# A change to a kernel

A Trainium2 kernel in raw Bass. Each change is traced through the code before it is run; then its result is given, and at the end why.

## The inputs

From the reference program:

~~~python
D_MODEL = 1024
BATCH = 1
SEQ = 128
DEPTH = 2
DEC_BATCH = 1
DEC_SEQ = 256
PAST_LEN = 128
GRID_W = 64
EPS = 1e-6
ATT_HEADS = 8
ATT_KV_HEADS = 2
HEAD_DIM = 64
ATT_GROUP = ATT_HEADS // ATT_KV_HEADS
ATT_W = ATT_HEADS * HEAD_DIM
KV_W = ATT_KV_HEADS * HEAD_DIM
ATT_COLS = ATT_W + 2 * KV_W
WINDOW = 128
BLK = 128
ROPE_BASE = 10000.0
RW_HEADS = 4
RW_HD = 64
RW_W = RW_HEADS * RW_HD
RW_W_RANK = 32
RW_A_RANK = 32
RW_G_RANK = 64
RW_COLS = 3 * RW_W + RW_W_RANK + RW_A_RANK + RW_G_RANK
RW_DECAY_SCALE = 0.606531
RW_GN_EPS = 64e-5
SSD_HEADS = 4
SSD_HD = 64
SSD_W = SSD_HEADS * SSD_HD
SSD_GROUPS = 2
SSD_STATE = 64
SSD_CONV_K = 3
SSD_CONV_DIM = SSD_W + 2 * SSD_GROUPS * SSD_STATE
SSD_CHUNK = 128
SSD_COLS = SSD_W + SSD_CONV_DIM + SSD_HEADS
IN_COLS = ATT_COLS + RW_COLS + SSD_COLS
MIX_W = ATT_W + RW_W + SSD_W
N_EXPERTS = 16
N_GROUPS = 4
EXP_PER_GROUP = N_EXPERTS // N_GROUPS
TOP_K = 2
D_FF = 256
MOE_BLK = 128
kernel_name = 'hybrid_diffusion_prefix_trunk_step'
~~~

The reference program's inputs, by name, type and shape:

~~~text
x_prompt: float32 [1, 128, 1024]
x_sample: float32 [1, 256, 1024]
cache_k: float32 [1, 2, 128, 2, 64]
cache_v: float32 [1, 2, 128, 2, 64]
state_rwkv: float32 [1, 2, 2, 4, 64, 64]
state_ssd: float32 [1, 2, 2, 4, 64, 64]
c: float32 [1, 1024]
c_ctx: float32 [1024]
w_mod: float32 [2, 1024, 6144]
b_mod: float32 [2, 6144]
norm1_w: float32 [2, 1024]
norm2_w: float32 [2, 1024]
w_in: float32 [2, 1024, 2436]
w_out: float32 [2, 1024, 1024]
q_norm_w: float32 [2, 64]
k_norm_w: float32 [2, 64]
attn_sink: float32 [2, 8]
rw_mu: float32 [2, 2, 896]
rw_w0: float32 [2, 2, 256]
rw_w_up: float32 [2, 2, 32, 256]
rw_a0: float32 [2, 2, 256]
rw_a_up: float32 [2, 2, 32, 256]
rw_g_up: float32 [2, 64, 256]
rw_k_k: float32 [2, 256]
rw_k_a: float32 [2, 256]
rw_r_k: float32 [2, 4, 64]
rw_ln_w: float32 [2, 256]
rw_ln_b: float32 [2, 256]
ssd_conv_w: float32 [2, 3, 512]
ssd_conv_b: float32 [2, 512]
ssd_dt_bias: float32 [2, 2, 4]
ssd_a_log: float32 [2, 2, 4]
ssd_d: float32 [2, 4]
ssd_norm_w: float32 [2, 256]
router_w: float32 [1024, 16]
router_bias: float32 [16]
exp_gate: float32 [2, 16, 1024, 256]
exp_up: float32 [2, 16, 1024, 256]
exp_down: float32 [2, 16, 256, 1024]
~~~

## The kernel

This version passes the check below. Parts that the changes do not touch are left out, as marked.

~~~python
import concourse.bass as bass
from concourse import mybir
from contextlib import ExitStack
DEPTH = 2
P = 128
D = 1024
KT = D // P
TILES = 3
COL = [0, P + 1, 2 * P + 1]
W = 3 * P + 1
LAT = COL[1]
TILE_COLUMNS = [(0, LAT), (LAT, COL[2]), (COL[2], W)]
# ... lines 13 to 23 left out
EXPERTS = 16
# ... lines 25 to 27 left out
SLOT = 64
HELD = 4
STORED = EXPERTS - HELD
BLOCKS = (TILES * P * TOP_K - EXPERTS) // SLOT + EXPERTS
MORE = BLOCKS - EXPERTS
MOST = (TILES * P - 1) // SLOT
ITEM = 2048
GATHERED = 4
# ... lines 36 to 38 left out
SLOTS = 5
MOD_CHUNKS = 12
MOD_PLACES = ["start", "norm1", "sc0", "sc2", "pv1", "pv2", "rw", "rw2", "rw3", "ssd", "gate", "norm2", "rows", "held", "tail"]
MOD_AT = {(0, "start"): 1, (0, "norm1"): 3, (0, "sc0"): 1, (0, "sc2"): 1, (0, "pv1"): 1, (0, "pv2"): 1,
          (0, "rw"): 1, (0, "rw2"): 1, (0, "rw3"): 1, (0, "ssd"): 1, (0, "gate"): 1, (0, "norm2"): 1, (0, "tail"): 1,
          (1, "norm1"): 1, (1, "sc0"): 1, (1, "sc2"): 1, (1, "pv1"): 1, (1, "pv2"): 1, (1, "rw"): 1,
          (1, "rw3"): 1, (1, "ssd"): 1, (1, "gate"): 1}
AFTER_U = {2: ["lora0", "lora1"], 3: ["lora2", "lora3"], 4: ["key_squares"], 6: ["rw_values"], 8: ["bonus"],
           12: ["qk_squares"], 13: ["v_columns"], 15: ["rotation"], 18: ["dt_sums"]}
def modulation_schedule():
    queue = [(l, c) for l in range(DEPTH) for c in range(MOD_CHUNKS)]
    out = {}
    for l in range(DEPTH):
# ... lines 52 to 56 left out
MOD_SCHEDULE = modulation_schedule()
def modulation_steps(l, place):
    out, pending = [], []
    for at in [(m, x) for m in range(DEPTH) for x in MOD_PLACES]:
        steps = [("modT", *chunk) for chunk in pending]
        pending = []
        for chunk in MOD_SCHEDULE[at]:
            steps.append(("mod", *chunk))
            steps += [("modT", *x) for x in pending]
            pending = [chunk]
# ... lines 67 to 76 left out
CHUNKS = 2 * TILES
# ... lines 78 to 82 left out
def batch_of(q, d):
    return RW_BATCHES.index((chunk_of(q, d) // 2, d))
def recurrence(q):
# ... lines 86 to 89 left out
    return out[:-2] + out[-1:] if q == CHUNKS - 1 else out
# ... lines 91 to 130 left out
    return out, at
LAYER_COLS, LAYER_N = columns([
    ("qw", 1), ("kw", 1), ("sink", 8), ("mu0", 7), ("mu1", 7),
    ("w0", 4), ("a0", 4), ("kk", 2), ("ka", 2), ("rk", 2), ("lnw", 2), ("lnb", 2), ("cw", 12), ("cb", 4),
# ... lines 135 to 145 stand in the diff
OUT_AHEAD, RW_FEATURES, SSD_FEATURES = 4, 4, 6
HELD_STEPS = [("gu", 12), ("gu", 13), ("hT", 12), ("xb", 14), ("down", 12), ("gu", 14), ("hT", 13), ("xb", 15),
              ("down", 13), ("early", 0), ("hT", 14), ("early", 1), ("down", 14), ("gu", 15), ("early", 2), ("hT", 15),
              ("down", 15)]
TURNED_BY_ACT = (14, 15)
def psum_plan():
    plan = []
    def g(consumer, *key):
        plan.append((key, consumer))
    def fill(l, place):
        for step in modulation_steps(l, place):
            g("a" if step[0] == "mod" else "v", *step)
    for l in range(DEPTH):
# ... lines 159 to 274 left out
        fill(l, "gate")
        g("a", "yms", l)
# ... lines 277 to 295 left out
        for b in range(STORED):
# ... lines 297 to 302 left out
            if b + 2 >= GATHERED:
# ... lines 304 to 328 left out
def weight_stream(plan):
    out = []
    for key, _ in plan:
        kind, l, rest = key[0], key[1], key[2:]
        if kind == "mod":
            out += [(("fixed", l, 2 * rest[0] + i), key) for i in range(2)]
        elif kind == "u" and rest[0] % 2 == 0:
            out.append((("fixed", l, MOD_ITEMS + rest[0] // 2), ("u", l, rest[0] + 1)))
        elif kind == "out" and rest[0] % 2 == 0 and rest[1] == 0:
            out.append((("fixed", l, MOD_ITEMS + IN_ITEMS + rest[0] // 2), ("out", l, rest[0] + 1, 1)))
        elif kind == "gu":
            out += [(("expert", l, rest[0], i), key) for i in range(2)]
        elif kind == "down":
            out.append((("expert", l, rest[0], 2), key))
    return out
KEPT = 2
U_HOMES, ARENA_HOMES = 3, 5
HOMES = [("ring", i) for i in range(SLOTS)] + [("u", i) for i in range(U_HOMES)] \
# ... lines 347 to 352 stand in the diff
    home, before, count, early = [], [], [], set()
    was_lent = False
    for n, (where, _) in enumerate(stream):
        kind = where[0]
        wide = kind == "expert" and where[2] < EXPERTS
        key = stream[n][1]
        at = order_of[key[:3] + (0,) if key[0] == "out" else key]
        lent = [l for l in range(DEPTH) if order_of["sc", l, 0, 0] < at <= order_of["out", l, 3, 0]]
        if lent and n and not was_lent:
            for i in range(KEPT, SLOTS):
                last[i] = None
        was_lent = bool(lent)
        if n and wide and stream[n - 1][0][0] != "expert":
            for i in range(SLOTS, len(HOMES)):
                last[i] = None
        used = lambda i: (-1, i) if last[i] is None else (order_of[stream[last[i]][1]], last[i])
        extra = [i for i in range(SLOTS, len(HOMES)) if wide and last[i] is None]
        if kind == "expert" and not wide:
            i = MORE_HOMES[where[2] % 2 * EXPERT_ITEMS + where[3]]
        elif wide and where[2] >= STORED - CLEAR:
            i = min((i for i in range(len(HOMES)) if i not in MORE_HOMES or where[2] >= STORED and HOMES[i][0] != "u"),
# ... lines 374 to 379 stand in the diff
            count.append((where[2] - EXPERTS) // 2 + 1)
        else:
            number[i] += 1
            count.append(number[i])
# ... lines 384 to 389 left out
    for n, (where, _) in enumerate(stream):
        if n not in early:
            loads.append(n)
        after = []
        nxt = stream[n + 1][0] if n + 1 < len(stream) else None
        if where[0] == "fixed" and where[2] == MOD_ITEMS + IN_ITEMS + OUT_ITEMS - 1:
            l, after = where[1], ["u", "arena"]
        if nxt is not None and nxt[0] == "expert" and where[0] == "fixed":
            l, after = nxt[1], after + ["sq", "hT"]
        loads += [m for m in sorted(early) if after and stream[m][0][1] == l and HOMES[home[m]][0] in after]
    def free_at(n):
        if before[n] is not None:
            return order_of[stream[before[n]][1]]
        l = stream[n][0][1]
        return order_of[{"ring": ("yms", l), "sq": ("ms", l, 2, 1), "hT": ("hm", l, TILES - 1, 1)}[HOMES[home[n]][0]]]
    for l in range(DEPTH):
        first = [n for n in loads if stream[n][0][:2] == ("expert", l) and
                 (HOMES[home[n]][0] in ("sq", "hT", "ring") if before[n] is None else stream[before[n]][0][0] == "fixed")]
        at = sorted(loads.index(n) for n in first)
        assert at == list(range(at[0], at[0] + len(at)))
        loads[at[0]:at[0] + len(at)] = sorted(first, key=lambda n: (free_at(n), n))
        more = [n for n in loads if stream[n][0][:2] == ("expert", l) and stream[n][0][2] >= EXPERTS]
        loads = [n for n in loads if n not in more]
        at = loads.index(next(n for n in loads if stream[n][0] == ("expert", l, STORED, 0)))
        loads[at:at] = more
    assert sorted(loads) == list(range(len(stream)))
    return home, before, count, loads
def program(nc, a):
# ... lines 418 to 422 left out
    with ctx:
        def sb(name, n):
            return ctx.enter_context(nc.sbuf_tensor("sb_" + name, [P, n], fp32))
        def sem(name):
            return ctx.enter_context(nc.semaphore(name))
# ... lines 428 to 431 left out
        ring = sb("ring", SLOTS * ITEM)
# ... lines 433 to 442 left out
        consts = sb("consts", CONST_N)
        cond = sb("cond", 16)
        scond = shaped(sb("scond", KT * 32)[:, :], KT, 32)
        mod = shaped(sb("mod", 96)[:, :], 48, 2)
# ... lines 447 to 451 left out
        AREN = 14390
        arena = sb("arena", AREN)
        state_rw = [shaped(sb(f"state_rw{l}", 256)[:, :], 4, 64) for l in range(DEPTH)]
        state_ssd = [shaped(sb(f"state_ssd{l}", 256)[:, :], 4, 64) for l in range(DEPTH)]
        new_k = [sb(f"new_k{l}", P) for l in range(DEPTH)]
        new_v = [sb(f"new_v{l}", P) for l in range(DEPTH)]
        rows = ctx.enter_context(nc.sbuf_tensor("sb_rows", [P, 2 * TILES], mybir.dt.uint32))
        block_expert = ctx.enter_context(
            nc.sbuf_tensor("sb_block_expert", [P, MORE + 1], mybir.dt.int32))
        x_slots = nc.dram_tensor("x_slots", (BLOCKS * SLOT, D), fp32, kind="Internal").ap()
        y_slots = nc.dram_tensor("y_slots", (BLOCKS * SLOT, D), fp32, kind="Internal").ap()
# ... lines 463 to 478 left out
        rw = [arena, 0, AREN]
# ... lines 480 to 484 left out
        S = [[carve(rw, 4, 64) for _ in range(2)] for _ in range(2)]
        S_kept = carve(rw, 4, 64)
        decay_half = carve(rw, 4, CHUNKS)
        half_total = carve(rw, 4, CHUNKS)
        decay_step = carve(rw, 4, CHUNKS)
# ... lines 490 to 493 left out
        scratch = [arena, rw[1], AREN]
# ... lines 495 to 499 left out
        lent = [ring, KEPT * ITEM, SLOTS * ITEM]
        probs = [carve(scratch, 8, 3 * P), carve(lent, 8, 3 * P)]
        diag = [carve(lent, 8, P) for _ in range(2)]
# ... lines 503 to 509 left out
        rw2 = [arena, reuse, AREN]
        tail = [u_flat, 0, 13 * (W + 2)]
        spare = [tmp, 0, 2 * W]
        g4 = [carve(rw2, 4, 4, 64) for _ in RW_BATCHES]
# ... lines 514 to 522 left out
        power = [carve(tail, 2, 4, 64) for _ in range(2)]
        x_sol = carve(tail, 4, 64)
        inv = [carve(tail, 4, 64) for _ in range(2)]
        invT = [carve(tail, 4, 64) for _ in RW_BATCHES]
        cross = [carve(spare, 4, 64) for _ in range(2)]
        r_values = [carve(tail, 4, 64) for _ in range(CHUNKS)]
        ar = shaped(hT_flat, 2, 2, 2, W)
        kb = shaped(sq_flat, 2, 2, 2, W)
        ss = [ring, KEPT * ITEM, SLOTS * ITEM]
# ... lines 532 to 536 left out
        ss = [arena, rw2[1], AREN]
# ... lines 538 to 541 left out
        ss = [arena, reuse, reuse + 2 * 1024]
        xdt = carve(ss, TILES, 2, 4, 64)
        ss = [arena, reuse + 2 * 1024, reuse + 6 * 1024]
# ... lines 545 to 547 left out
        mo = [arena, 0, AREN]
        rt = carve(mo, 24, 48)
        cmp = carve(mo, MORE, EXPERTS)
# ... lines 551 to 554 left out
        hidT = [carve(mo, P) for _ in range(2)]
        xb = [x[:, ITEM:ITEM + D] for x in (sq_flat, hT_flat)]
        xbT = carve(mo, GATHERED, KT, SLOT)
        ye = [carve(mo_tmp, 512), carve(mo, 512)]
        arena_homes = [carve(mo, ITEM) for _ in range(ARENA_HOMES)]
# ... lines 560 to 562 left out
        home_at = [ring[:, i * ITEM:(i + 1) * ITEM] for i in range(SLOTS)] + u_homes + arena_homes \
# ... lines 564 to 567 left out
        picks_2 = carve(mo2, TILES, GATHERED * SLOT)
        picks = carve(mo2, TILES, GATHERED * SLOT)
# ... lines 570 to 572 left out
        share_tm = carve(at_o, TILES, HELD, 2, SLOT)
        share_2 = carve(at_o, HELD, 2, SLOT)
        at_o = [o_flat, 0, KT * W]
        held = [carve(at_o, 512) for _ in range(HELD)]
        logits = tmp[0:32 * TILES, W:W + P]
        def C(name, rows=slice(0, P)):
            lo, hi = CONST_COLS[name]
            return consts[rows, lo:hi]
# ... lines 581 to 592 left out
        stream = weight_stream(plan)
        home, item_before, item_count, load_order = homes_of(stream, plan)
        index = {key: n for n, (key, _) in enumerate(plan)}
        read_no = {}
        count = {"a": 0, "v": 0}
        for key, consumer in plan:
            count[consumer] += 1
            read_no[key] = count[consumer]
# ... lines 601 to 604 left out
        def open_bank(pe, *key):
            n = index[key]
            assert n == opened[0], (key, plan[opened[0]])
# ... lines 608 to 612 left out
        def bank_ahead(pe, *key):
            old, consumer = plan[index[key] - 8]
            pe.wait_ge(psum_read[consumer], read_no[old])
            return banks[index[key] % 8]
        def filled(eng, *key):
            eng.wait_ge(psum_filled, index[key] + 1)
            return banks[index[key] % 8]
        def read(*key):
            consumer = plan[index[key]][1]
            released[consumer] += 1
            assert read_no[key] == released[consumer], key
            return psum_read[consumer]
        def taken(eng, *key):
            eng.wait_ge(psum_read[plan[index[key]][1]], read_no[key])
        def blocks_used(eng, l):
            eng.wait_ge(blocks_ready, l + 1)
            return eng.value_load(block_expert[0:1, MORE:MORE + 1], min_val=0, max_val=BLOCKS)
        def block_groups(l, b):
            return index["gu", l, b], index["down", l, BLOCKS - 1] + 1
        def reads_before(consumer, n):
            return sum(c == consumer for _, c in plan[:n])
        def skip_reads(eng, consumer, l, b):
            first, end = block_groups(l, b)
            before = reads_before(consumer, first)
            n = reads_before(consumer, end) - before
            if n:
                eng.wait_ge(psum_read[consumer], before)
                eng.nop().then_inc(psum_read[consumer], n)
        item_ready = [sem(f"weights_ready_{name}{i}") for name, i in HOMES]
        consts_loaded = sem("consts_loaded")
        cond_loaded = sem("cond_loaded")
        x_loaded = sem("x_loaded")
        small_loaded = sem("small_loaded")
        out_written = sem("out_written")
        y_out_written = sem("y_out_written")
        gaps_cleared = sem("gaps_cleared")
# ... lines 649 to 686 left out
        gated_sq_ready = sem("gated_sq_ready")
# ... lines 688 to 699 left out
        more_xb_loaded = [[sem(f"xb_loaded_{l}_{b}") for b in range(EXPERTS, BLOCKS)] for l in range(DEPTH)]
        more_ready = [[sem(f"more_weights_ready_{l}_{i}") for i in range(2 * EXPERT_ITEMS)] for l in range(DEPTH)]
        share_ready = sem("share_ready")
        y_written = [sem(f"y_written{i}") for i in range(2)]
        more_y_written = [[sem(f"y_written_{l}_{b}") for b in range(EXPERTS, BLOCKS)] for l in range(DEPTH)]
        def block_before(b, n=1):
            order = list(range(STORED)) + list(range(EXPERTS, BLOCKS)) + list(range(STORED, EXPERTS))
            return order[order.index(b) - n]
        def blocks_done(b):
            order = list(range(STORED)) + list(range(EXPERTS, BLOCKS)) + list(range(STORED, EXPERTS))
            return order.index(b) + 1
        def tokens_at(b):
            half = slice(0, SLOT) if b < EXPERTS else slice(SLOT, 2 * SLOT)
            return xb[b % 2][half, :], half
        def turned_at(b):
            return xbT[:, b % GATHERED if b < EXPERTS else GATHERED - 2 + b % 2, :, :]
# ... lines 716 to 724 left out
        block = ctx.enter_context(nc.Block())
        @block.sync
        def _(sp):
            sp.dma_start(cond[:, :], a["cond"][:, :]).then_inc(cond_loaded, 16)
            def home_free(l, n):
# ... lines 730 to 740 stand in the diff
                elif name == "hT":
                    filled(sp, "hm", l, TILES - 1, 1)
            def stage_of(n):
                return int(index[stream[n][1]] > index["yt", 0, TILES - 1, 1])
            def load_item(l, n, src):
                home_free(l, n)
                sp.dma_start(home_at[home[n]], src).then_inc(item_ready[home[n]], 16)
            def load_more(l, b, used):
                if b == BLOCKS:
                    return
                items = [n for n, (where, _) in enumerate(stream) if where[:3] == ("expert", l, b)]
                with sp.If(used > b):
                    expert = sp.value_load(block_expert[0:1, b - EXPERTS:b - EXPERTS + 1], min_val=0,
                                           max_val=EXPERTS - 1)
                    for j, n in enumerate(items):
                        home_free(l, n)
                        sp.dma_start(home_at[home[n]], a["weights"]
                                     [bass.ds(expert * EXPERT_ITEMS + (l * LAYER_ITEMS + DENSE_ITEMS + j), 1)]
                                     .rearrange("a p n -> (a p) n")).then_inc(more_ready[l][b % 2 * EXPERT_ITEMS + j], 16)
                    load_more(l, b + 1, used)
            for m, n in enumerate(load_order):
# ... lines 762 to 771 stand in the diff
                    b, j = where[2:]
                    if (b, j) == (5, 0) and l < DEPTH - 1:
                        sp.wait_ge(mix_ready, l + 1)
                        sp.dma_start(small[:, :], a["small"][l + 1]).then_inc(small_loaded, 16)
                    if b < EXPERTS:
                        load_item(l, n, a["weights"][l * LAYER_ITEMS + DENSE_ITEMS + b * EXPERT_ITEMS + j])
                    elif j == 0 and b == EXPERTS:
                        load_more(l, b, blocks_used(sp, l))
                else:
                    load_item(stage_of(n), n, a["weights"][l * LAYER_ITEMS + where[2]])
            for t, (lo, hi) in enumerate(TILE_COLUMNS):
                taken(sp, "yt", DEPTH - 1, t, 1)
                sp.dma_start(shaped(a["y"][:, :], KT, W)[:, :, lo:hi], xT[:, :, lo:hi]).then_inc(y_out_written, 16)
            sp.wait_ge(y_out_written, 16 * TILES)
        @block.gpsimd
        def _(pool):
            pool.wait_ge(zeros_set, 1)
            filled(pool, "u", 0, 3)
            pool.dma_start(x_slots.rearrange("(b p) c -> p b c", p=SLOT),
                           bc(o_flat[0:SLOT, 0:D], 1, BLOCKS)).then_inc(slots_cleared, 16)
            pool.dma_start(y_slots[STORED * SLOT:, :].rearrange("(b p) c -> p b c", p=SLOT),
                           bc(o_flat[0:SLOT, 0:D], 1, BLOCKS - STORED)).then_inc(slots_cleared, 16)
            for l in range(DEPTH):
# ... lines 795 to 814 left out
                def load_tokens(b):
                    if b >= EXPERTS + 2 or GATHERED + 2 <= b < EXPERTS:
                        taken(pool, "xb", l, b - 2)
                    loaded = xb_loaded[b % 2] if b < EXPERTS else more_xb_loaded[l][b - EXPERTS]
                    pool.dma_start(tokens_at(b)[0], x_slots[b * SLOT:(b + 1) * SLOT, :]).then_inc(loaded, 16)
                pool.wait_ge(scattered, 6 * 16 * (l + 1))
                for b in (GATHERED, GATHERED + 1, EXPERTS, EXPERTS + 1):
                    load_tokens(b)
                def store_block(b):
                    taken(pool, "down", l, b)
                    for k in range(2):
                        pool.dma_start(y_slots[b * SLOT:(b + 1) * SLOT, 512 * k:512 * k + 512],
                                       ye[b % 2][SLOT * k:SLOT * k + SLOT, :])\
                            .then_inc(more_y_written[l][b - EXPERTS], 16)
                for b in range(STORED):
                    if GATHERED + 2 <= b + 4 < EXPERTS:
# ... lines 831 to 855 left out
            pool.wait_ge(out_written, 16 * 4 * DEPTH)
        HALVES = (slice(0, 64), slice(64, P))
        @block.tensor
        def _(pe):
            items = [0]
            def next_item():
                n = items[0]
                where = stream[n][0]
                if where[0] == "expert" and where[2] >= EXPERTS:
                    ready = more_ready[where[1]][where[2] % 2 * EXPERT_ITEMS + where[3]]
# ... lines 866 to 870 left out
            def mm(out, lhsT, rhs, start=True, stop=True):
                return nc.tensor.matmul(out, lhsT, rhs, start=start, stop=stop, skip_group_check=True)
            def tr(out, in_, n=P):
                return nc.tensor.transpose(out, in_, C("ident")[0:n, 0:n])
            def keep_warm(bank, n):
                for _ in range(n):
                    mm(bank[:, 0:W], C("head"), C("restart"))
            def first_mean_square(l):
# ... lines 879 to 885 stand in the diff
                            pe.wait_ge(xsq_ready, KT * 3 * l + (t if l else k) + 1)
                        last = mm(bank[:, lo:hi], C("ones"), sq[:, k, lo:hi], k == 0, k == KT - 1)
                last.then_inc(psum_filled, 1)
                if l:
                    fill(l, "start")
                fill(l, "norm1")
            def second_mean_square(l, half):
                lo, hi = OUT_COLUMNS[half]
                bank = open_bank(pe, "ms", l, 2, half)
                for k in range(KT):
                    pe.wait_ge(xsq_ready, KT * (3 * l + 1 + half) + k + 1)
                    last = mm(bank[:, lo:hi], C("ones"), sq[:, k, lo:hi], k == 0, k == KT - 1)
# ... lines 898 to 904 left out
            def fill(l, place):
                for kind, ml, c in modulation_steps(l, place):
                    bank = open_bank(pe, kind, ml, c)
                    if kind == "mod":
                        if (ml, c) == (0, 0):
                            pe.wait_ge(cond_ready, 1)
                        for i in range(2):
                            item = shaped(next_item(), 4, 512)
                            for k in range(4):
                                for j in range(4):
                                    last = mm(bank[32 * j:32 * j + 32, 0:P], scond[:, 4 * i + k, :],
                                              item[:, k, j * P:(j + 1) * P], i + k == 0, i * k == 3)
                    else:
                        if (ml, c) == (0, 0):
                            pe.wait_ge(consts_loaded, 16)
                        taken(pe, "mod", ml, c)
                        last = tr(bank[:, 0:P], mod_rows[c % 2][:, 0:P])
                    last.then_inc(psum_filled, 1)
            def in_projection(l):
                for c in range(U_TILES):
                    if c % 2 == 0:
                        item = next_item()
# ... lines 927 to 932 left out
                                last = mm(bank[32 * j:32 * j + 32, 0:W], item[:, at + k * DT_PLACE:at + (k + 1) * DT_PLACE],
                                          hT[:, k, :], i == 0, i == 1)
                        last.then_inc(psum_filled, 1)
# ... lines 936 to 941 stand in the diff
                if step[:4] == "lora":
                    i = int(step[4])
                    parts = [("wl", (i // 2, i % 2), 0, 32), ("al", (i // 2, i % 2), 32, 64)]
                    if i < 2:
                        parts.append(("gg", (i,), 64, P))
                    banks_ = [open_bank(pe, name, l, *key) for name, key, _, _ in parts]
                    pe.wait_ge(lora_ready, l + 1)
                    for bank, (_, _, r0, r1) in zip(banks_, parts):
                        mm(bank[:, 0:W], Lp("lora", slice(r0, r1))[:, i * P:(i + 1) * P], mixed_lora[r0:r1, 0, :])\
                            .then_inc(psum_filled, 1)
                elif step == "key_squares":
                    for i in range(2):
                        bank = open_bank(pe, "kkn", l, i)
                        pe.wait_ge(kk_sq_ready, l + 1)
                        mm(bank[:, 0:W], C("head"), sq[:, i, :]).then_inc(psum_filled, 1)
# ... lines 957 to 963 left out
                elif step == "bonus":
                    for i in range(2):
                        bank = open_bank(pe, "bon", l, i)
                        pe.wait_ge(bonus_in_ready, l + 1)
                        mm(bank[:, 0:W], C("head"), sq[:, 2 + i, :]).then_inc(psum_filled, 1)
                elif step == "qk_squares":
                    for i in range(5):
                        bank = open_bank(pe, "qkms", l, i)
                        pe.wait_ge(qk_sq_ready, l + 1)
                        mm(bank[:, 0:W], C("head"), sq[:, i, :]).then_inc(psum_filled, 1)
# ... lines 974 to 983 left out
                elif step == "rotation":
                    for i in range(5):
                        bank = open_bank(pe, "rope", l, i)
                        pe.wait_ge(qn_ready, 5 * l + i + 1)
                        mm(bank[:, 0:2 * P], C("rot"), qn[:, i, LAT:W]).then_inc(psum_filled, 1)
            def attention(l):
                def att_scores(t):
# ... lines 991 to 1001 left out
                    for m in range(4):
                        banks_ = [open_bank(pe, "sc", l, t, 2 * m + g) for g in range(2)]
                        for swapped in ("", "_swapped"):
                            for g, side in enumerate(HALVES):
                                mm(banks_[g][:, band:band + P], C("ident" + swapped, side),
# ... lines 1007 to 1012 left out
                def att_values(t):
                    for g in range(2):
                        for b in range(key_tiles(t)):
                            bank = open_bank(pe, "pT", l, t, g, b)
                            if (t, g, b) == (0, 0, 0):
                                keep_warm(bank, 3)
# ... lines 1019 to 1288 left out
            def mixer_ends(l):
                ssd_output(l, 0)
                for i in range(2):
                    bank = open_bank(pe, "gnm", l, i)
                    pe.wait_ge(gn_in_ready, l + 1)
                    mm(bank[:, 0:W], C("head"), y_rw[:, i, :]).then_inc(psum_filled, 1)
                ssd_output(l, 1)
                for i in range(2):
                    bank = open_bank(pe, "gnv", l, i)
                    pe.wait_ge(gn_sq_ready, l + 1)
                    mm(bank[:, 0:W], C("head"), sq[:, i, :]).then_inc(psum_filled, 1)
# ... lines 1300 to 1325 left out
            def out_projection(l):
# ... lines 1327 to 1343 left out
                pe.wait_ge(gated_sq_ready, l + 1)
# ... lines 1345 to 1366 left out
            def moe(l):
# ... lines 1368 to 1390 left out
                mm(bank[:, 32:48], C("ones"), rt[:, 16, 0:16], False, True).then_inc(psum_filled, 1)
# ... lines 1392 to 1410 left out
                def transposed(b):
                    bank = open_bank(pe, "xb", l, b)
                    if b < EXPERTS:
                        each = (EXPERTS - GATHERED) // 2
                        pe.wait_ge(xb_loaded[b % 2], 16 * (l * each + (b - GATHERED) // 2 + 1))
# ... lines 1416 to 1455 left out
                def add_held(banks_, t, blocks, gathered_too):
                    if gathered_too:
                        pe.wait_ge(y_summed, TILES * l + t + 1)
                        for k, bank in enumerate(banks_):
                            for i in range(4):
                                c = (4 * k + i) * P
                                mm(bank[:, i * P:(i + 1) * P], y1[:, t, c:c + P], C("ident"), i == 0, False)
# ... lines 1463 to 1474 left out
                for b in range(STORED):
# ... lines 1476 to 1480 left out
                    if b + 2 >= GATHERED:
# ... lines 1482 to 1522 left out
            for l in range(DEPTH):
# ... lines 1524 to 1534 left out
        @block.scalar
        def _(act):
# ... lines 1537 to 1545 left out
            def inverse_root(out, n, eps, *key, cols=(0, W)):
                bank = filled(act, *key)
                link(f(out, bank[:, cols[0]:cols[1]], ACT.Ln, bias=C(eps), scale=1.0 / n))
                f(out, out, ACT.Exp, scale=-0.5).then_inc(read(*key), 1)
            def logarithms(out, n, eps, keys):
                for i, key in enumerate(keys):
                    bank = filled(act, *key)
                    last = f(out[:, i, :], bank[:, 0:W], ACT.Ln, bias=C(eps), scale=1.0 / n)
                    last.then_inc(read(*key), 1)
                taken(act, *keys[-1])
            def fill(l, place):
                for kind, ml, c in modulation_steps(l, place):
                    if kind == "modT":
                        continue
                    bank = filled(act, "mod", ml, c)
                    f(mod_rows[c % 2][:, 0:P], bank[:, 0:P], ACT.Copy).then_inc(read("mod", ml, c), 1)
            def first_norm(l):
                if l:
                    for t, (lo, hi) in enumerate(TILE_COLUMNS):
                        taken(act, "yt", l - 1, t, 1)
                        f(sq[:, :, lo:hi], xT[:, :, lo:hi], ACT.Square).then_inc(xsq_ready, KT - 2 if t == 2 else 1)
                    fill(l - 1, "tail")
                else:
                    act.wait_ge(consts_loaded, 16)
                    act.wait_ge(x_loaded, 16)
                    for k in range(KT):
                        f(sq[:, k, :], xT[:, k, :], ACT.Square).then_inc(xsq_ready, 1)
                inverse_root(tmp[:, 0:W], D, "eps", "ms", l, 1)
                if l:
                    fill(l, "start")
                fill(l, "norm1")
                shifts(KT * 3 * l, 0, SEGMENTS)
                nc.scalar.preload_act_table(ACT.Sigmoid)
            def second_norm(l):
                for half, (lo, hi) in enumerate(OUT_COLUMNS):
# ... lines 1581 to 1583 left out
                    inverse_root(tmp[:, lo:hi], D, "eps", "ms", l, 2, half, cols=(lo, hi))
# ... lines 1585 to 1588 left out
            def shifts(before, first, segments):
                for k in range(KT):
                    act.wait_ge(h_scaled, before + k + 1)
                    for g, lo, hi in segments:
                        last = f(hT[:, k, lo:hi], hT[:, k, lo:hi], ACT.Identity,
                                 bias=mod[:, first + k, g:g + 1])
# ... lines 1595 to 1600 stand in the diff
                        f(u[:, tile, 1:W + 1], bank[:, 0:W], ACT.Copy).then_inc(read("u", l, c), 1)
                    if c == 0:
                        act.wait_ge(lora_in_ready, l + 1)
                        f(mixed_lora[0:32, 0, :], mixed_lora[0:32, 0, :], ACT.Tanh)
# ... lines 1605 to 1613 left out
            def after_u(l, step):
# ... lines 1615 to 1625 left out
                elif step == "key_squares":
                    both = shaped(tmp[:, :], 2, W)
                    logarithms(both, 1, "eps_kk", [("kkn", l, i) for i in range(2)])
# ... lines 1629 to 1633 left out
                elif step == "qk_squares":
                    logarithms(qn, 64, "eps", [("qkms", l, i) for i in range(5)])
# ... lines 1636 to 1648 left out
            def attention(l):
# ... lines 1650 to 1669 left out
                def copies(t):
                    for g in range(2):
                        for b in range(key_tiles(t)):
                            if plan[index["pT", l, t, g, b]][1] == "a":
# ... lines 1674 to 1716 left out
            def rwkv_step(l, step, b):
# ... lines 1718 to 1721 left out
                def copy(out, *key):
                    bank = filled(act, *key)
                    n = out.shape[1] * out.shape[2]
                    f(out, shaped(bank[:, 0:n], out.shape[1], out.shape[2]), ACT.Copy).then_inc(read(*key), 1)
# ... lines 1726 to 1777 left out
            def moe(l):
# ... lines 1779 to 1790 left out
                def gate(b):
# ... lines 1792 to 1795 left out
                def copy_tokens(b):
                    bank = filled(act, "xb", l, b)
                    f(turned_at(b), shaped(bank[:, :], KT, SLOT), ACT.Copy).then_inc(read("xb", l, b), 1)
                def gathered(pair):
                    for k in range(2):
                        bank = filled(act, "xp", l, pair, k)
                        f(xbT[:, 2 * pair:2 * pair + 2, 4 * k:4 * k + 4, :].rearrange("p b c s -> p c b s"),
                          shaped(bank[:, :], 4, 2, SLOT), ACT.Copy).then_inc(read("xp", l, pair, k), 1)
                def store_block(b):
                    taken(act, "down", l, b)
                    for k in range(2):
                        act.dma_start(y_slots[b * SLOT:(b + 1) * SLOT, 512 * k:512 * k + 512],
                                      ye[b % 2][SLOT * k:SLOT * k + SLOT, :]).then_inc(y_written[b % 2], 16)
# ... lines 1809 to 1873 left out
        def _(dve):
# ... lines 1875 to 2313 left out
            def ssd_gate(l):
# ... lines 2315 to 2318 left out
                tt(sq[:, 2:4, :], y_ssd, y_ssd, ALU.mult).then_inc(gated_sq_ready, 1)
# ... lines 2320 to 2331 left out
            def routing(l):
# ... lines 2333 to 2374 left out
                ts(first, C("rank16"), -float(SLOT), float(EXPERTS * SLOT), ALU.mult, ALU.add)
                link(ts(from_0, C("rank16"), float(SLOT), -float(SLOT), ALU.mult, ALU.add))
                bank = filled(dve, "pos", l)
                ts(rt[:, 20, :], bank[:, 0:48], SLOT - 0.5, None, ALU.is_gt)
# ... lines 2379 to 2384 left out
                link(v.tensor_tensor_scan(ends, C("ones")[:, 0:16], nb, 0.0, ALU.mult, ALU.add))
                link(tt(more, ends, nb, ALU.subtract))
                link(stt(more, more, float(SLOT), from_0, ALU.mult, ALU.add))
# ... lines 2388 to 2394 left out
                def pick(pair):
                    s = slice(pair * P, (pair + 1) * P)
                    for t in range(TILES):
                        last = ts(picks_2[:, t, s], C("slot")[:, s], rt[:, 22, 3 + t:4 + t], None, ALU.is_equal)
                    link(last)
                    for t in range(TILES):
                        last = stt(picks[:, t, s], C("slot")[:, s], rt[:, 22, t:t + 1], picks_2[:, t, s],
# ... lines 2402 to 2404 left out
                link(tt(cmp, bc(ends, 1, MORE), bc(C("block"), 2, EXPERTS), ALU.is_le))
                link(v.tensor_reduce(rt[:, 23, 0:MORE], cmp, X, ALU.add))
                link(ts(rt[:, 23, 0:MORE], rt[:, 23, 0:MORE], float(EXPERTS - 1), None, ALU.min))
                ts(block_expert[:, MORE:MORE + 1], rt[:, 18, 31:32], float(EXPERTS), None, ALU.add)
                v.tensor_copy(block_expert[:, 0:MORE], rt[:, 23, 0:MORE]).then_inc(blocks_ready, 1)
# ... lines 2410 to 2418 left out
            def moe(l):
# ... lines 2420 to 2432 left out
                def shares(t):
                    slots = bc(shaped(C("slot"), HELD, SLOT), 2, 2)
                    row, w = rt[:, 22, 6:12], w12
                    if t == 0:
                        link(ts(row, rt[:, 22, 0:6], float(-STORED * SLOT), None, ALU.add))
# ... lines 2438 to 2472 left out
                def added(name, t):
                    for k in range(2):
                        bank = filled(dve, name, l, t, k)
                        for i in range(4):
                            n = 4 * k + i
                            out = xT[:, n, COL[t]:COL[t] + P]
                            last = stt(out, bank[:, i * P:(i + 1) * P], mod[:, 40 + n, min(t, 1):min(t, 1) + 1],
# ... lines 2480 to 2504 left out
            v.memset(scond, 0.0).then_inc(scond_cleared, 1)
            v.memset(u[:, :, 0:1], 0.0)
            v.memset(u[:, :, W + 1:W + 2], 0.0)
            v.memset(o_flat[:, :], 0.0).then_inc(zeros_set, 1)
            v.memset(cols[:, :], 0.0).then_inc(gaps_cleared, 1)
            dve.wait_ge(gaps_cleared, 1)
            dve.wait_ge(consts_loaded, 16)
            dve.wait_ge(x_loaded, 16)
            for l in range(DEPTH):
                if l == 0:
                    fill(l, "start")
                first_norm(l)
                dve.wait_ge(small_loaded, 16 * (l + 1))
# ... lines 2518 to 2520 left out
                    v.memset(o[:, :, P:LAT], 0.0)
                keep = cols[:, 0:7]
                link(tt(keep, Lp("mu0"), Lp("mu1"), ALU.add))
# ... lines 2524 to 2529 stand in the diff
                        v.tensor_copy(u[:, tile, 1:W + 1], bank[:, 0:W]).then_inc(read("u", l, c), 1)
                    if c == 0:
                        token_shift(l, 6).then_inc(lora_in_ready, 1)
# ... lines 2533 to 2562 left out
                fill(l, "gate")
# ... lines 2564 to 2577 left out
def constants():
# ... lines 2579 to 2582 left out
    rot = np.zeros((P, P), np.float32)
    for m in range(P):
        if m % 32 < 16:
            rot[m + 16, m] = -1.0
        else:
            rot[m - 16, m] = 1.0
# ... lines 2589 to 2591 left out
    c = {
        "head": same(64), "ident": np.eye(P), "rot": rot, "ident64": small(np.eye(P)), "before": strict[0],
        "inv": np.concatenate([small(same(16))] + [small(same(2 * n) - same(n) + np.eye(P)) for n in (16, 32)], 1),
    }
    for d in range(2):
        c[f"rw{d}"] = np.concatenate([small(strict[d]), small(incl[d])], 1)
        c[f"nd{d}"] = small(strict[1 - d] * same(16))
        c[f"ssd{d}"] = np.where(incl[d], 0.0, NEG)
    for name in ("ident", "ssd0", "ssd1"):
# ... lines 2601 to 2606 left out
    restart = np.ones((P, W), np.float32)
# ... lines 2608 to 2613 left out
    c["eps"], c["eps_kk"], c["eps_gn"] = EPS, 1e-12, GN_EPS
    c["ones"] = np.ones((P, P))
    c["places"] = (row % 32 == col[:, 0:DT_ROWS] % 32).astype(np.float32)
    c["block"] = np.broadcast_to(np.arange(MORE), (P, MORE))
    c["slot"] = np.broadcast_to(np.arange(GATHERED * SLOT), (P, GATHERED * SLOT))
# ... lines 2619 to 2628 left out
def kernel(**inputs):
# ... lines 2630 to 2639 left out
    weights = np.zeros((DEPTH * LAYER_ITEMS, P, ITEM), np.float32)
    n = 0
    for l in range(DEPTH):
# ... lines 2643 to 2664 left out
    small = np.zeros((DEPTH, P, LAYER_N), np.float32)
# ... lines 2666 to 2697 left out
    consts = np.zeros((P, CONST_N), np.float32)
# ... lines 2699 to 2724 left out
~~~

## The check

Each version is built for the chip and then run in the instruction-level simulator with its race detector on. The run must end, and the outputs must be finite and agree with the reference within bounds. A version can fail by a data race, a semaphore race, a deadlock, NaN or inf, wrong values, a read of memory that it has not written, or a refusal by the build. The simulator fills memory that was never written with NaN and refuses most reads of bytes that still belong to an earlier tile.

## Change 1, to the kernel above

~~~diff
--- before.py
+++ after.py
@@ -135,11 +135,13 @@
     ("dtb", 1), ("alog", 1), ("dskip", 2), ("nw", 2), ("lora", 512), ("kc", 128), ("vc", 128),
     ("srw", 256), ("sssd", 256)])
 CONST_COLS, CONST_N = columns([
-    ("head", 128), ("ident", 128), ("rot", 128),
+    ("ones", 128), ("ident", 128), ("bmod0", 48), ("bmod1", 48),
+    ("n1_0", 8), ("n1_1", 8), ("n2_0", 8), ("n2_1", 8), ("eps", 1), ("eps_kk", 1), ("eps_gn", 1),
+    ("head", 128), ("rot", 128),
     ("inv", 192), ("ident64", 64), ("rw0", 128), ("rw1", 128), ("nd0", 64), ("nd1", 64), ("before", 128),
     ("places", 64), ("ssd0", 128), ("ssd1", 128), ("ident_swapped", 128), ("ssd1_swapped", 128), ("ssd0_swapped", 128), ("restart64", W), ("cos", 256), ("sin", 256), ("restart", W), ("rank16", 16), ("rank4", 4),
-    ("router", 256), ("rbias", 16), ("ones", 128), ("block", MORE), ("slot", GATHERED * SLOT), ("bmod0", 48), ("bmod1", 48),
-    ("n1_0", 8), ("n1_1", 8), ("n2_0", 8), ("n2_1", 8), ("eps", 1), ("eps_kk", 1), ("eps_gn", 1)])
+    ("router", 256), ("rbias", 16), ("block", MORE), ("slot", GATHERED * SLOT)])
+NORM_CONSTS = CONST_COLS["eps_gn"][1]
 OUT_COLUMNS = [(0, COL[2]), (COL[2], W)]
 OUT_SEGMENTS = [[(0, 0, P), (1, LAT, COL[2])], [(1, COL[2], W)]]
 FIRST_LAST = 2
@@ -347,6 +349,7 @@
     + [("arena", i) for i in range(ARENA_HOMES)] + [("sq", 0), ("hT", 0)]
 MORE_HOMES = [HOMES.index(x) for x in (("u", 0), ("u", 1), ("u", 2), ("arena", 0), ("arena", 1), ("arena", 2))]
 CLEAR = 3
+GATE_CHUNKS = [chunk for l in range(DEPTH) for chunk in MOD_SCHEDULE[l, "gate"]]
 def homes_of(stream, plan):
     order_of = {key: n for n, (key, _) in enumerate(plan)}
     last, number = [None] * len(HOMES), [0] * len(HOMES)
@@ -374,6 +377,10 @@
                     key=used)
         elif kind == "fixed" and where[2] == MOD_ITEMS + IN_ITEMS:
             i = HOMES.index(("hT", 0))
+        elif key[0] == "mod" and key[1:] in GATE_CHUNKS:
+            i = HOMES.index(("u", where[2] % 2))
+        elif 2 <= n < 2 + ARENA_HOMES:
+            i = HOMES.index(("arena", n - 2))
         else:
             i = extra[0] if extra else min(range(len(HOMES) if wide else KEPT if lent else SLOTS), key=used)
         if kind == "expert" and not wide:
@@ -730,11 +737,15 @@
                 name, i = HOMES[home[n]]
                 if name == "hT" and stream[n][0][0] == "fixed":
                     filled(sp, "yS", l, CHUNKS - 1)
+                elif name == "u" and stream[n][0][0] == "fixed":
+                    filled(sp, "y", l, CHUNKS - 1, 1)
+                elif name == "arena" and stream[n][0][0] == "fixed":
+                    return
                 elif item_before[n] is not None:
                     filled(sp, *stream[item_before[n]][1])
                 elif name == "u":
-                    sp.wait_ge(gated_sq_ready, l + 1)
-                elif name == "arena" or name == "ring" and n >= SLOTS:
+                    filled(sp, "yms", l)
+                elif name == "arena" or name == "ring" and n >= SLOTS + ARENA_HOMES:
                     sp.wait_ge(mix_ready, l + 1)
                 elif name == "sq":
                     filled(sp, "ms", l, 2, 1)
@@ -762,10 +773,10 @@
                 where = stream[n][0]
                 kind, l = where[:2]
                 if m == 2:
-                    sp.dma_start(consts[:, :], a["consts"][:, :]).then_inc(consts_loaded, 16)
+                    sp.dma_start(consts[:, 0:NORM_CONSTS], a["consts"][:, 0:NORM_CONSTS]).then_inc(consts_loaded, 16)
                     sp.dma_start(xT, shaped(a["x"][:, :], KT, W)).then_inc(x_loaded, 16)
-                if m == 8:
-                    filled(sp, "mod", 0, 2)
+                if m == 10:
+                    sp.dma_start(consts[:, NORM_CONSTS:], a["consts"][:, NORM_CONSTS:]).then_inc(consts_loaded, 16)
                 if m == 9:
                     sp.dma_start(small[:, :], a["small"][0]).then_inc(small_loaded, 16)
                 if kind == "expert":
@@ -879,7 +890,8 @@
                 bank = open_bank(pe, "ms", l, 1)
                 if l == 0:
                     pe.wait_ge(consts_loaded, 16)
-                    keep_warm(bank, 6)
+                    for _ in range(6):
+                        mm(bank[:, 0:W], C("ones"), consts[:, 0:W])
                 for t, (lo, hi) in enumerate(TILE_COLUMNS if l else [(0, W)]):
                     for k in range(KT):
                         if l == 0 or k == 0:
@@ -936,6 +948,8 @@
                     else:
                         project(item, (c % 2) * KT * P, hT, KT, bank[:, 0:W], P,
                                 KT * 3 * l if c == 0 else None).then_inc(psum_filled, 1)
+                    if l + c == 0:
+                        pe.wait_ge(consts_loaded, 32)
                     for step in AFTER_U.get(c, ()):
                         after_u(l, step)
             def after_u(l, step):
@@ -1595,6 +1609,8 @@
                     last.then_inc(h_ready, 1)
             def in_projection(l):
                 for c in range(U_TILES):
+                    if l + c == 0:
+                        act.wait_ge(consts_loaded, 32)
                     if c % 2:
                         bank = filled(act, "u", l, c)
                         tile = U_ORDER[c]
@@ -2524,6 +2540,8 @@
                 ts(cols[:, 8:10], Lp("ka"), -1.0, 1.0, ALU.mult, ALU.add)
                 link(ts(keep, keep, -1.0, 1.0, ALU.mult, ALU.add))
                 for c in range(U_TILES):
+                    if l + c == 0:
+                        dve.wait_ge(consts_loaded, 32)
                     if c % 2 == 0:
                         bank = filled(dve, "u", l, c)
                         tile = U_ORDER[c]
~~~

### Trace

1. Hunks in order.
   - `CONST_COLS`: reordered, with "ones", "ident", bmod, norm and eps columns first. `NORM_CONSTS` marks the end of "eps_gn".
   - `GATE_CHUNKS`: modulation chunks scheduled at place "gate".
   - `homes_of`: gate chunks go to u homes 0 and 1. Stream items 2 to 6 go to arena homes 0 to 4.
   - `home_free`: a fixed item in u waits on bank "y", and a fixed item in arena returns at once. An expert in u waits on "yms" instead of `gated_sq_ready`. The ring threshold becomes 10.
   - sp loads: consts are split into two DMAs on `consts_loaded`, at m == 2 and m == 10, and the "mod", 0, 2 wait at m == 8 is removed.
   - PE: warm-up now reads `C("ones")` and `consts[:, 0:W]`. A wait for 32 comes after u tile 0.
   - ACT and DVE: a wait for 32 before u tile 0.

2. Column arithmetic. The head of the table is 128 + 128 + 48 + 48 + 4*8 + 3 = 387 columns, so `NORM_CONSTS` is 387. W = 3*128 + 1 = 385. The warm-up reads columns 0 to 384 and "ones" at 0 to 127, all covered by the first DMA. The result goes to the "ms" bank before `mm(..., k == 0, ...)` starts afresh over columns 0:W. This closes.

3. Which constants are read before the second DMA has landed? The PE transposes read "ident" and the mean square reads "ones". ACT reads "eps" in `inverse_root`. All of these lie below 387. The n1 and bmod columns are also below 387, though the DVE lines that read them are left out. "head" and "rot" come in `after_u` steps, the earliest at c = 4, after `pe.wait_ge(consts_loaded, 32)` at c = 0. The ACT and DVE waits for 32 stand before tile 0. Coverage by value closes for the printed readers, provided each semaphore value means what the code takes it to mean.

4. Early homes. Item 0 takes ring 0 and item 1 ring 1, since unused homes have key (-1, i). Items 2 to 6 take arena 0 to 4. Items 7, 8 and 9 take ring 2, 3 and 4. Item 10 is the first that reuses a ring slot, which matches `n >= SLOTS + ARENA_HOMES` = 10. For items 0 to 9 `item_before` is None, and `home_free` falls through or returns. There is no missing load wait here, because these homes have no earlier contents.

5. Could a mixer write to the arena overtake PE's reads of items 2 to 6? With (0,"start") = 1 and (0,"norm1") = 3, four chunks use items 0 to 7. PE consumes them before u tile 0. An arena writer that depends on a u bank is therefore behind those reads by PE's order and `psum_filled`. Any earlier arena writer would stand in left-out lines, so nothing there carries the verdict.

6. Gate items in u. In the plan `fill(l, "gate")` precedes `g("a", "yms", l)`. PE reads the gate weights before it fills "yms", so `filled(sp, "yms", l)` orders an expert load into u after them. PE also waits on `gated_sq_ready` before "yms" (`pe.wait_ge(gated_sq_ready, l + 1)`), so the former condition is still implied. The gate load itself waits for `filled(sp, "y", l, CHUNKS - 1, 1)`. Which u bytes are still live then is in left-out lines.

7. Does the changed sp order deadlock? Before m == 10 sp waits on nothing, so it reaches the second constants DMA freely. PE, ACT and DVE wait for 32, which that DMA supplies. Item 10 waits for a ring item consumed by an early modulation group, and that group needs none of the constants. No cycle appears at the start.

8. Now the semaphore itself. The two increments are `sp.dma_start(consts[:, 0:NORM_CONSTS], ...).then_inc(consts_loaded, 16)` at m == 2 and `sp.dma_start(consts[:, NORM_CONSTS:], ...).then_inc(consts_loaded, 16)` at m == 10. The waits at 16 are in PE (`first_mean_square`, and `fill` for chunk (0, 0)), in ACT (`first_norm`) and in DVE (before the layer loop). Is the second DMA issued only after the first has completed?

9. The sp instructions from m == 2 to m == 10 are: constants part one, xT, item 2 (arena, returns), items 3 to 6 (the same), items 7 and 8 (ring 2 and 3, no wait), small at m == 9, item 9 (ring 4, no wait), then constants part two. The only wait in that span in the old code, `filled(sp, "mod", 0, 2)` at m == 8, is deleted. Left-out lines of `homes_of` settle `early`, but the printed `after` logic inserts early items only at the last out item or before experts, so the first ten entries stay 0 to 9. sp does not wait for `consts_loaded` or for any consumer of it.

10. Does one queue order them? The Trainium skill's DMA: Bandwidth & Descriptors page says completion is not FIFO per issuing engine, and that a semaphore counts up to 16 independent DMA engines. It warns that two DMAs in flight on one semaphore can let a wait for 16 pass on increments from the later one. Here 16 can be met by, say, 14 increments from part one and 2 from part two. PE would then read "ones" or "ident" with some partitions not landed. The wait for 32 needs both in full and is sound. The waits for 16 are not.

11. Can the other semaphores be misread likewise? `x_loaded` has one DMA. `small_loaded` gets its second DMA only after `mix_ready`. Each home in `item_ready` is used once among items 0 to 9, and item 10 waits for the group that consumed its predecessor. The fault is confined to `consts_loaded`.

12. Weighing: the column split, coverage, early homes and u reuse hold as far as they are printed. What remains is the threshold 16 on a semaphore with two unordered DMAs. It is met at the very start of the kernel and does not depend on data. A race detector should report the semaphore, ahead of or together with the derived data race on consts. The forecast is a semaphore race, with some chance that the checker treats DMAs of one queue as completing in order.

Verdict before the run: it fails with a semaphore race (chance of passing: 17 in 100).

### Result

The version failed with a semaphore race.

~~~text
SemaphoreRace: PE (I-1743) waits for semaphore $118 consts_loaded >= 16, which can be met by SP (I-55) (incremented it to 16) and also by SP (I-66) (incremented it to 32): on hardware the wait may pass after either.
~~~

## Trying a fix

Steps 9 and 10 found it: I-55 and I-66 are likely the two constants DMAs at `m == 2` and `m == 10`. PE's I-1743 needs their increments ordered; a wait on `consts_loaded` for 16 before the second DMA supplies that for every consumer without another semaphore.

~~~diff
--- before.py
+++ after.py
@@ -777,4 +777,5 @@
                     sp.dma_start(xT, shaped(a["x"][:, :], KT, W)).then_inc(x_loaded, 16)
                 if m == 10:
+                    sp.wait_ge(consts_loaded, 16)
                     sp.dma_start(consts[:, NORM_CONSTS:], a["consts"][:, NORM_CONSTS:]).then_inc(consts_loaded, 16)
                 if m == 9:
~~~

The second increment then follows the first in full, so 16 means part one in PE, ACT and DVE, and 32 means both parts. The wait needs only a DMA already issued, so it closes no cycle, and no count changes. The remaining risk is a second fault hidden behind this one: an early arena writer, a gate load into bytes of `u` still live, or an unseen reader of late constants. Chance of passing: 80 in 100.

The patched version passed the check.

The run confirms that ordering the second constants DMA after the first closes the reported race, and none of the risks in the forecast showed in the simulator; the patched version was not run on a chip. It is a cure: 16 on `consts_loaded` can now come only from the first part. It gives up the overlap of the two constants transfers, and sp's later loads also stand behind the new wait.

## Why change 1 failed

The deciding rule is the race message's own, and the Trainium skill's DMA: Bandwidth & Descriptors page agrees: a wait identifies a transfer only if no other transfer in flight can supply its count. An increment ordered after the wait, or after the increments that the wait counted, is harmless. The kernel before the change was protected because one DMA carried all the constants.

By that page a chip could be harmed too: PE, ACT or DVE could read constants that have not landed (not run).

The trace in hindsight. The forecast was right, and steps 8 to 10 decided it. Step 9 is false where it says "The only wait in that span in the old code": items 5 to 9 then reused ring slots, so `home_free` also waited with `filled(sp, *stream[item_before[n]][1])`, five more waits, on mod groups 0, 0, 1, 1 and 2. The new code has none of the six, so the finding stands. Steps 3, 5, 6 and 9 leaned partly on left-out lines. The pass of the patched version clears, in the simulator, the early arena homes, the gate items in u and the column split.

To carry over. When one DMA is split into two on the same semaphore, check every wait for the first part's count: unless the second is issued only after the first has completed, that count does not identify the first part.
